# A change to a kernel

A Trainium2 kernel in raw Bass. Each change is traced through the code before it is run; then its result is given, and at the end why.

## The inputs

From the reference program:

~~~python
D_MODEL = 1024
BATCH = 1
SEQ = 2048
DEPTH = 1
DEC_BATCH = 8
DEC_SEQ = 8
PAST_LEN = 16384
PAGE_SIZE = 128
MIX_W = D_MODEL
N_HEADS_ATT = 8
N_KV_HEADS = 2
HEAD_DIM_ATT = 64
GQA_GROUP = N_HEADS_ATT // N_KV_HEADS
ATT_W = N_HEADS_ATT * HEAD_DIM_ATT
WINDOW = 128
ATT_BLOCK = WINDOW
NUM_BUCKETS = 32
MAX_DISTANCE = 128
N_HEADS_MLSTM = 4
DV_MLSTM = (MIX_W - ATT_W) // N_HEADS_MLSTM
DK_MLSTM = DV_MLSTM // 2
MLSTM_W = N_HEADS_MLSTM * DV_MLSTM
MLSTM_CHUNK = 64
D_FF = 4 * D_MODEL
EPS = 1e-6
SPLIT_SIZES = (ATT_W, N_KV_HEADS * HEAD_DIM_ATT, N_KV_HEADS * HEAD_DIM_ATT,
               N_HEADS_MLSTM * DK_MLSTM, N_HEADS_MLSTM * DK_MLSTM, MLSTM_W, MLSTM_W,
               2 * N_HEADS_MLSTM)
IN_COLS = sum(SPLIT_SIZES)
kernel_name = 'hymba_swa_sink_mlstm_decode_step'
_drawn_inputs = setup_inputs
def setup_inputs(seed: int = 0) -> dict:
    key = jax.random.key(seed)
    ks = jax.random.split(key, 24)
    f32 = jnp.float32
    nrm = lambda k, shape, scale: scale * jax.random.normal(k, shape, f32)
    win_cache = min(WINDOW, PAST_LEN)
    return {
        'x_prompt': nrm(ks[0], (BATCH, SEQ, D_MODEL), 1.0),
        'x_sample': nrm(ks[1], (DEC_BATCH, DEC_SEQ, D_MODEL), 1.0),
        'cache_k_win': nrm(ks[2], (DEPTH, DEC_BATCH, win_cache, N_KV_HEADS, HEAD_DIM_ATT), 1.0),
        'cache_v_win': nrm(ks[3], (DEPTH, DEC_BATCH, win_cache, N_KV_HEADS, HEAD_DIM_ATT), 1.0),
        'state_C': nrm(ks[4], (DEPTH, DEC_BATCH, N_HEADS_MLSTM, DK_MLSTM, DV_MLSTM), 0.3),
        'state_n': nrm(ks[5], (DEPTH, DEC_BATCH, N_HEADS_MLSTM, DK_MLSTM), 0.3),
        'state_m': 1.0 + nrm(ks[6], (DEPTH, DEC_BATCH, N_HEADS_MLSTM), 0.5),
        'rel_bias': nrm(ks[7], (NUM_BUCKETS, N_HEADS_ATT), 0.5),
        'norm_mix': 1.0 + nrm(ks[8], (DEPTH, D_MODEL), 0.02),
        'w_in': nrm(ks[9], (DEPTH, D_MODEL, IN_COLS), D_MODEL ** -0.5),
        'b_gates': jnp.concatenate([nrm(ks[10], (DEPTH, N_HEADS_MLSTM), 0.1),
                                    3.0 + nrm(ks[11], (DEPTH, N_HEADS_MLSTM), 0.1)], axis=-1),
        'attn_sinks': nrm(ks[12], (DEPTH, N_HEADS_ATT), 0.5),
        'norm_attn_out': 1.0 + nrm(ks[13], (DEPTH, ATT_W), 0.02),
        'norm_mlstm_out': 1.0 + nrm(ks[14], (DEPTH, MLSTM_W), 0.02),
        'w_out': nrm(ks[15], (DEPTH, MIX_W, D_MODEL), MIX_W ** -0.5),
        'norm_mlp': 1.0 + nrm(ks[16], (DEPTH, D_MODEL), 0.02),
        'w_up': nrm(ks[17], (DEPTH, D_MODEL, D_FF), D_MODEL ** -0.5),
        'w_down': nrm(ks[18], (DEPTH, D_FF, D_MODEL), D_FF ** -0.5),
        'norm_final': 1.0 + nrm(ks[19], (D_MODEL,), 0.02),
    }
def setup_inputs(seed=0):
    import zlib
    import numpy as np
    out = dict(_drawn_inputs(seed))
    spreads = {}
    factors = {'attn_sinks': 8.0,
     'norm_attn_out': 5.334,
     'norm_mlstm_out': 5.588,
     'norm_mlp': 3.784,
     'norm_final': 2.839}
    for name, (base, spread) in spreads.items():
        noise = np.random.default_rng([zlib.crc32(name.encode()), seed]).standard_normal(out[name].shape)
        drawn = base * np.exp(spread * noise) if base else spread * noise
        out[name] = __import__('jax').numpy.asarray(drawn.astype(out[name].dtype))
    for name, factor in factors.items():
        out[name] = (out[name] * factor).astype(out[name].dtype)
    return out
~~~

## The kernel

This version passes the check below. Parts that the changes do not touch are left out, as marked.

~~~python
import math
from contextlib import ExitStack
import concourse.bass as bass
from concourse import mybir
F32 = mybir.dt.float32
F32R = mybir.dt.float32r
ALU = mybir.AluOpType
ACT = mybir.ActivationFunctionType
AX_X = mybir.AxisListType.X
P = 128
D = 1024
KT = D // P
SEQ = 2048
DECB, DECT = 8, 8
NS = DECB * DECT
H, KVH, DH = 8, 2, 64
GQ = H // KVH
WIN = 128
HM, DK, DV = 4, 64, 128
FF = 4 * D
NBUCKET = 32
EPS = 1e-6
LEAST = -3e38
MASKED = -1e30
C_QA, C_KA, C_VA, C_QM, C_KM, C_VM = 0, 512, 640, 768, 1024, 1280
C_END = 2312
NQ = 4
TQ = SEQ // NQ
BLK = TQ // P
TMAX = TQ + NS
FM_TILES = [(0, 1), (2, 3), (4,), (5, 6), (7,), (8,)]
FM_COLS = [C_QA, C_QA + 256, C_KA, C_QM, C_KM, C_KM + P]
N_FM = 9
TMW = 290
N_TM, N_OP, OPW = 4, 4, 256
FC = 512
NC = FF // FC
U_F, U_T, U_O, U_M = 0, 6, 10, 14
UNITS = U_M + 4 * NC
PIECES = 2 * UNITS
RAW = 2
UNIT_BUFS = 2
WMAX = KT * TMW
def unit_of(u):
    if u < U_T:
        return "F", u, P * len(FM_TILES[u])
    if u < U_O:
        return "T", u - U_T, TMW
    if u < U_M:
        return "O", u - U_O, OPW
    return "M", u - U_M, 256
def dmas_of(u):
    return 2 if u == U_T else 1
LANDED, _n = [], [0] * RAW
for _p in range(PIECES):
    _n[_p % RAW] += dmas_of(_p // 2)
    LANDED.append(_n[_p % RAW])
LANDED_PER = list(_n)
S_IN = 16 * (1 + 16 + 3 + 4 + 32)
PER_VEC, PER_ACT = 124, 12
class Signal:
    def __init__(self, sem, per, first=0):
        self.sem, self.per, self.first = sem, per, first
        self.n = 0
    newest = None
    def by(self, ins, k=1):
        ins.then_inc(self.sem, k)
        self.n += k
        Signal.newest = (self, self.n)
        return self.n
    @staticmethod
    def settle(eng, q):
        sig, n = Signal.newest
        sig.wait(eng, q, n)
    def wait(self, eng, q, n):
        v = q * self.per + n + self.first
        if isinstance(v, int) and v <= 0:
            return
        eng.wait_ge(self.sem, v)
def tokens_of(last):
    if last:
        return TMAX, [(j, P) for j in range(BLK)] + [(BLK, NS)], [(0, TMAX // 2), (TMAX // 2, TMAX // 2)]
    return TQ, [(j, P) for j in range(BLK)], [(0, TQ)]
MLP_HEAD = [("U", 0)]
MLP_BODY = 3
MLP_TAIL = [("U", NC - 1), ("D", NC - 2), ("D", NC - 1)]
def hymba_layer(nc, x_prompt, x_sample, cache_k_win, cache_v_win, state_C, state_n, state_m, rel_bias,
# ... lines 88 to 92 left out
    with ctx:
        def sb(name, shape, dt=F32, where=ctx):
            return where.enter_context(nc.sbuf_tensor(name, shape, dt))
        raw = [sb(f"w_raw{s}", [P, WMAX // 2]) for s in range(RAW)]
        w_hi = [sb(f"w_hi{b}", [P, WMAX], F32R) for b in range(UNIT_BUFS)]
        w_lo = [sb(f"w_lo{b}", [P, WMAX], F32R) for b in range(UNIT_BUFS)]
# ... lines 99 to 115 left out
        PT = sb("PT", [P, 4, 4 * P])
        st = sb("st", [P, 160])
# ... lines 118 to 133 left out
        DT = sb("DT", [P, HM, P], where=phase)
        ST = sb("ST", [P, HM, P], where=phase)
# ... lines 136 to 150 left out
        def flat(t):
            return t[(slice(None),) * len(t.shape)].rearrange("p a b c -> p (a b c)" if len(t.shape) == 4 else "p a b -> p (a b)")
# ... lines 153 to 156 left out
        s_bias = flat(bias)[:, 0:768].rearrange("p (n k) -> p n k", n=4)
        ckT = flat(bias)[:, 1024:2048].rearrange("p (b c) -> p b c", b=DECB)
        qIm = flat(bias0).rearrange("p (b i t) -> p b i t", b=DECB, i=2)
        Cs = vm[:, 0:BLK, :, :].rearrange("p j h e -> p (j h) e")
        omf = flat(om)
        cv = omf[:, 0:1024].rearrange("p (b c) -> p b c", b=DECB)
        qs = omf[:, 1024:1280].rearrange("p (b h t) -> p b h t", b=DECB, h=GQ)
        osn = omf[:, 1280:1536]
        osg = omf[:, 1536:1792].rearrange("p (h t) -> p h t", h=GQ)
        smask = omf[0:NS, 1792:1984].rearrange("p (n t) -> p n t", n=3)
        ofseq = omf[0:NS, 1984:1992]
        zs = slice(TQ, TMAX)
        ps = [ctx.enter_context(nc.psum_tensor(f"ps{b}", [P, 512], F32)) for b in range(8)]
        bias_dram = nc.dram_tensor("bias_rows", [H, P, 3 * P], F32, kind="Internal").ap()
        def signal(name, per, first=0):
            return Signal(ctx.enter_context(nc.semaphore(name)), per, first)
        const_in = signal("const_in", 0)
        setup = signal("setup", 0)
        bias_row = signal("bias_row", 0)
        bias_sb = signal("bias_sb", 0)
        bias_out = signal("bias_out", 0)
        bias_in = signal("bias_in", 0)
        w_landed = [signal(f"w_landed{s}", 16 * LANDED_PER[s]) for s in range(RAW)]
        w_high = signal("w_high", PIECES)
        w_split = signal("w_split", PIECES, RAW)
        x_in = [signal(f"x_in{j}", 16 * (j < BLK)) for j in range(BLK + 1)]
        ssq = signal("ssq", 3 * BLK)
        var = signal("var", 3 + 2 * BLK)
        guess = signal("guess", 3 + 2 * BLK)
        normed = signal("normed", 2 * BLK)
        turned = signal("turned", 4 * BLK)
        gained = signal("gained", 6 * BLK)
        high = signal("high", 6 * BLK)
        split = signal("split", 6 * BLK)
        fm_out, fm_read = signal("fm_out", N_FM), signal("fm_read", N_FM)
        swapped = signal("swapped", 32)
        tm_out, tm_read = signal("tm_out", 4 * BLK), signal("tm_read", 4 * BLK)
        op_out, op_read = signal("op_out", 4 * BLK), signal("op_read", 4 * BLK)
        up_out, up_read = signal("up_out", 4 * NC), signal("up_read", 4 * NC)
        u_sq = signal("u_sq", 4 * NC)
        u_high, u_split = signal("u_high", 4 * NC), signal("u_split", 4 * NC)
        dn_out, dn_read = signal("dn_out", 2 * BLK * NC), signal("dn_read", 2 * BLK * NC)
        y_made = signal("y_made", BLK)
        y_out = [signal(f"y_out{j}", 16 * 2) for j in range(2)]
        fin_out = signal("fin_out", 0)
        f_abs, l_one, lf_ok = signal("f_abs", 1), signal("l_one", 1), signal("lf_ok", 1)
        g_rows, r_rows, g_cols, c_cols = signal("g_rows", 1), signal("r_rows", 1), signal("g_cols", 1), signal("c_cols", 3)
        sc_out, sc_read = signal("sc_out", 2 * BLK), signal("sc_read", H * BLK)
        negmax, sumexp, es_arg, es_ok = signal("negmax", BLK), signal("sumexp", H * BLK), signal("es_arg", BLK), signal("es_ok", BLK)
        p_ok = signal("p_ok", H * BLK)
        pt_out, pt_vec, pt_act = signal("pt_out", 4 * BLK), signal("pt_vec", 2 * BLK), signal("pt_act", 2 * BLK)
        o_out, o_sq, o_sum, o_ss = signal("o_out", BLK), signal("o_sq", BLK), signal("o_sum", BLK), signal("o_ss", BLK)
        m_out, m_add, ib_ok, d_ok = signal("m_out", BLK), signal("m_add", BLK), signal("ib_ok", BLK), signal("d_ok", BLK)
        s_out, s_ok = signal("s_out", BLK), signal("s_ok", BLK)
        k_out, kw_ok = signal("k_out", BLK), signal("kw_ok", BLK)
        qi_ok, n_out, n_read = signal("qi_ok", BLK), signal("n_out", BLK), signal("n_read", BLK)
        c_out, c_ok = signal("c_out", BLK), signal("c_ok", BLK)
        e_o = signal("e_o", BLK)
        h_ok, h_sq, hn_ok, h_out = signal("h_ok", BLK), signal("h_sq", BLK), signal("hn_ok", BLK), signal("h_out", BLK)
        carried = signal("carried", 2)
        (s_in, s_bias0, s_abs, s_lone, s_lf, s_rows, s_rowsok, s_rrows, s_cols, s_ccols, s_kout, s_kok, s_qin, s_sout, s_nmax, s_sum,
         s_esa, s_esok, s_mout, s_ib, s_dadd, s_d, s_tout, s_k2, s_st, s_q, s_kw, s_eo, s_h, s_hsq, s_hn, s_hout,
         s_p_ok, s_ptout, s_ptv, s_pta, s_o, s_os, s_on, s_osq, s_osum, s_oss, s_kwm, s_c, s_cok, s_new, s_res, s_nst) = (
            signal("s_" + n, 0) for n in (
                "in bias0 abs lone lf rows rowsok rrows cols ccols kout kok qin sout nmax sum "
                "esa esok mout ib dadd d tout k2 st q kw eo h hsq hn hout "
                "p_ok ptout ptv pta o os on osq osum oss kwm c cok new res nst").split())
        bias_ps, setup0, bias0_ok, vec_end = signal("bias_ps", 0), signal("setup0", 0), signal("bias0_ok", 1), signal("vec_end", 0)
        kwin_ps, kwin_ok = signal("kwin_ps", 0), signal("kwin_ok", 0)
        vec = signal("vec", PER_VEC)
        act = signal("act", PER_ACT)
        bucket = bias[0:NBUCKET + 1, 0:2, :].rearrange("p a b -> p (a b)")[:, 0:3 * P]
        bias_by_distance = bias[0:H, 2:4, :].rearrange("p a b -> p (a b)")[:, 0:3 * P]
        rel_rows = bias[0:NBUCKET + 1, 4, 0:H]
        def unit_shape(u):
            kind, i, w = unit_of(u)
            return (4, 512) if kind == "M" and mlp_unit(i)[0] == "D" else (KT, w)
        def mlp_unit(m):
            order = MLP_HEAD + [(k, c) for i in range(MLP_BODY) for k, c in (("U", 2 * i + 1), ("D", 2 * i), ("U", 2 * i + 2), ("D", 2 * i + 1))] + MLP_TAIL
            kind, c = order[m // 2]
            return kind, c, m % 2
        every = [v for v in locals().values() if isinstance(v, Signal)]
        chunk_parity = {}
        kinds = MLP_HEAD + [(k, c) for i in range(MLP_BODY) for k, c in (("U", 2 * i + 1), ("D", 2 * i), ("U", 2 * i + 2), ("D", 2 * i + 1))] + MLP_TAIL
        for n, (kind, c) in enumerate(kinds):
            chunk_parity[U_M + 2 * n] = chunk_parity[U_M + 2 * n + 1] = c % 2
        block = ctx.enter_context(nc.Block())
        @block.sync
        def _(sp):
            for dst, src in ((square[:, :, :], c_square),                              (bias[0:NBUCKET, 4, 0:H], rel_bias), (bucket, c_bucket),
                             (g_final[:, :], norm_final.partition_broadcast(P)),
                             (sink[:, :], attn_sinks[0, :].partition_broadcast(P)),
                             (bgate[:, :], b_gates[0, :].partition_broadcast(P))):
                sp.dma_start(dst, src).then_inc(const_in.sem, 16)
            with nc.allow_non_contiguous_dma("a few gains, one element a row"):
                for dst, g in ((gains[:, 0, :], norm_mix), (gains[:, 2, :], norm_mlp), (gains[:, 1, 0:4], norm_attn_out), (gains[:, 1, 4:8], norm_mlstm_out)):
                    sp.dma_start(dst, g[0, :].rearrange("(k p) -> p k", p=P)).then_inc(const_in.sem, 16)
            def load(q, p, src, shift=0):
                s = p % RAW
                w_split.wait(sp, q, p + 1 - RAW + shift)
                n = src.shape[1] * src.shape[2]
                dst = raw[s][:, 0:n].rearrange("p (a b) -> p a b", b=src.shape[2])
                sp.dma_start(dst, src).then_inc(w_landed[s].sem, 16)
            def mlp_piece(q, p, kind, c, half, k, shift=0):
                if kind == "U":
                    src = w_up[0, k * 512:(k + 1) * 512, bass.ds(c * FC + half * 256, 256)].rearrange("(a p) n -> p a n", p=P)
                else:
                    src = w_down[0, bass.ds(c * FC + k * 256, 256), half * 512:(half + 1) * 512].rearrange("(a p) n -> p a n", p=P)
                load(q, p, src, shift)
            def quarter(q):
                for u in range(U_M):
                    kind, i, w = unit_of(u)
                    for k in range(2):
                        p = 2 * u + k
                        r = slice(k * 512, (k + 1) * 512)
                        if kind == "F":
                            src = w_in[0, r, FM_COLS[i]:FM_COLS[i] + w]
                        elif kind == "O":
                            src = w_out[0, r, i * OPW:(i + 1) * OPW]
                        elif i:
                            c = C_VM + i * TMW - P
                            src = w_in[0, r, c:c + TMW]
                        else:
                            s = p % RAW
                            w_split.wait(sp, q, p + 1 - RAW)
                            dst = raw[s][:, 0:4 * TMW].rearrange("p (a b) -> p a b", b=TMW)
                            for a, b, c in ((0, P, C_VA), (P, TMW, C_VM)):
                                sp.dma_start(dst[:, :, a:b], w_in[0, r, c:c + b - a].rearrange("(a p) n -> p a n", p=P)).then_inc(w_landed[s].sem, 16)
                            continue
                        load(q, p, src.rearrange("(a p) n -> p a n", p=P))
                p = 2 * U_M
                for m in range(2):
                    for k in range(2):
                        mlp_piece(q, p, "U", 0, m, k)
                        p += 1
                with sp.Fori(0, MLP_BODY) as i:
                    at = p
                    for kind, c in (("U", 2 * i + 1), ("D", 2 * i), ("U", 2 * i + 2), ("D", 2 * i + 1)):
                        for half in range(2):
                            for k in range(2):
                                mlp_piece(q, at, kind, c, half, k, 16 * i)
                                at += 1
                p += 16 * MLP_BODY
                for kind, c in MLP_TAIL:
                    for half in range(2):
                        for k in range(2):
                            mlp_piece(q, p, kind, c, half, k)
                            p += 1
# ... lines 305 to 307 left out
        def unit_used(eng, q, last, u, i):
            T, tiles, splits = tokens_of(last)
            NT, NN = len(tiles), len(splits)
# ... lines 311 to 317 left out
            else:
                kind, c, half = mlp_unit(n)
                if kind == "U":
                    up_out.wait(eng, q, 4 * NN * c + 2 * NN * (half + 1) + 8 * NN * i)
                else:
                    dn_out.wait(eng, q, 2 * NT * c + NT * (half + 1) + 4 * NT * i)
        def split_act(eng, q, last, u, k, i=0):
            p = 2 * u + k
            n = split_len(u)
            w_landed[p % RAW].wait(eng, q, 16 * LANDED[p] + 16 * 16 // RAW * i)
            if k == 0:
                before = u - UNIT_BUFS
                if u == 0 and not (isinstance(q, int) and q == 0):
                    unit_used(eng, q - 1, last, UNITS - 2, 0)
                elif u == 1:
                    dn_out.wait(eng, q, 0)
                elif before == U_M + 1 and not isinstance(i, int):
                    unit_used(eng, q, last, before, 0)
                    dn_out.wait(eng, q, 4 * len(tokens_of(last)[1]) * i)
                elif u > 1:
                    unit_used(eng, q, last, before, i)
            b = u % UNIT_BUFS
            w_high.by(eng.activation(w_hi[b][:, k * n:(k + 1) * n], raw[p % RAW][:, 0:n], ACT.Copy))
        def split_vec(eng, q, u, k, i=0):
            p = 2 * u + k
            n = split_len(u)
            b = u % UNIT_BUFS
            w_high.wait(eng, q, p + 1 + 16 * i)
            w_split.by(eng.tensor_tensor(w_lo[b][:, k * n:(k + 1) * n], raw[p % RAW][:, 0:n],
                                         w_hi[b][:, k * n:(k + 1) * n].bitcast(F32), ALU.subtract))
        def split_len(u):
            a, b = unit_shape(u)
            return a * b // 2
        def mlp_walk(eng, q, last, step):
            u = U_M
            for kind, c in MLP_HEAD:
                for half in range(2):
                    step(kind, c, half, u, 0)
                    u += 1
            with eng.Fori(0, MLP_BODY) as i:
                v = u
                for kind, c in (("U", 2 * i + 1), ("D", 2 * i), ("U", 2 * i + 2), ("D", 2 * i + 1)):
                    for half in range(2):
                        step(kind, c, half, v, i)
                        v += 1
            u += 8 * MLP_BODY
            for kind, c in MLP_TAIL:
                for half in range(2):
                    step(kind, c, half, u, 0)
                    u += 1
        def count_check(*names):
            for sig in names:
                assert sig.n == sig.per, (sig.sem.name, sig.n, sig.per)
            for sig in names:
                sig.n = 0
        def y_tile(j):
            return wide[:, 4 * (j % 2):4 * (j % 2) + 4, :].rearrange("p a b -> p (a b)")
        def xn_tile(j):
            return y_tile(j)
        def score_at(h):
            return 2 * (h % 2) + h // GQ, (h // 2) % 2 * 2 * P
        def turned_at(b):
            return b // 2 + 2 * (b % 2)
        def tmp_tile(n):
            return PT[:, n % 2, :]
        @block.gpsimd
        def _(pool):
            pool.wait_ge(bias_sb.sem, 1)
            pool.dma_start(bias_dram, bias_by_distance.unsqueeze(1).broadcast_to([H, P, 3 * P])).then_inc(bias_out.sem, 16)
            setup0.by(pool.memset(bias0[:, :, :], MASKED))
            pool.wait_ge(bias_out.sem, 16)
            for h in range(H):
# ... lines 390 to 399 left out
            QL = NQ - 1
            c_ok.wait(pool, QL, BLK)
            h_ok.wait(pool, QL, BLK)
            pt_out.wait(pool, QL, 4 * BLK)
            s_bias0.by(pool.memset(s_bias, MASKED))
            pool.dma_start(ck, cache_k_win[0].rearrange("b w g d -> w b (g d)")).then_inc(s_in.sem, 16)
            pool.dma_start(cv, cache_v_win[0].rearrange("b w g d -> w b (g d)")).then_inc(s_in.sem, 16)
            pool.dma_start(omf[0:NS, 1792:1992], c_sample).then_inc(s_in.sem, 16)
            with nc.allow_non_contiguous_dma("n, and short rows of the bias"):
# ... lines 409 to 430 left out
                for par in range(2):
                    rs = slice(par * DK, (par + 1) * DK)
                    pool.dma_start(C_sample[0].rearrange("b h d e -> (b h) d e").rearrange("(n g) d e -> g d n e", g=2)[par], Cs[rs, :, 0:DV]).then_inc(s_res.sem, 16)
                    pool.dma_start(n_sample[0].rearrange("b h d -> (b h) d").rearrange("(n g) d -> g d n", g=2)[par], Cs[rs, :, DV]).then_inc(s_res.sem, 16)
            vec_end.wait(pool, 0, 1)
            with nc.allow_non_contiguous_dma("a few state values"):
                for par in range(2):
# ... lines 438 to 444 left out
            pool.wait_ge(s_res.sem, 16 * 4)
            y_out[0].wait(pool, NQ - 1, 16 * 3)
            y_out[1].wait(pool, NQ - 1, 16 * 2)
        @block.scalar
        def _(eng):
            def exp(out, in_, **kw):
                return eng.activation(out, in_, ACT.Exp, **kw)
            def guess_rsqrt(q, n, v, y):
                var.wait(eng, q, n)
                t = act.by(eng.activation(y, v, ACT.Ln))
                act.wait(eng, q, t)
                guess.by(exp(y, y, scale=-0.5))
            def high_part(q, n, dst, src):
                gained.wait(eng, q, n)
                high.by(eng.activation(dst, src, ACT.Copy))
            def norm(q, tiles, base, which):
                NT = len(tiles)
                for j, R in tiles:
                    if which == 0:
                        x_in[j].wait(eng, q, 16)
                    elif which == 1:
                        op_read.wait(eng, q, 4 * NT)
                    else:
                        dn_read.wait(eng, q, 2 * NC * NT)
                    ssq.wait(eng, q, NT * which + j)
                    ssq.by(eng.activation(PT[0:R, 2:4, :].rearrange("p a b -> p (a b)"), x1[0:R, j, :], ACT.Square, accum_out=st[0:R, j:j + 1]))
                guess_rsqrt(q, which + 1 + (2 * NT if which else 0), st[:, 8:8 + BLK + 1], st[:, 16:16 + BLK + 1])
                if which == 2:
                    return
                for m in range(2 * NT):
                    j, R = tiles[m // 2]
                    k = 4 * (m % 2)
                    high_part(q, base + m + 1, a_hi[:, k:k + 4, j * P:j * P + R], tmp_tile(m)[:, 0:4 * R].rearrange("p (k t) -> p k t", k=4))
            def quarter(q, last):
                T, tiles, splits = tokens_of(last)
                NT, NN = len(tiles), len(splits)
                for sig in every:
                    sig.n = 0
                for j, R in tiles:
                    src = x_sample.rearrange("b t d -> (b t) d") if j == BLK else x_prompt[0, bass.ds(q * TQ + j * P, P), :]
                    y_made.wait(eng, q, 0)
                    eng.dma_start(x1[0:R, j, :], src).then_inc(x_in[j].sem, 16)
                up_out.wait(eng, q, 0)
                norm(q, tiles, 0, 0)
                dn_out.wait(eng, q, 0)
                o = 0
                for u in range(U_T):
# ... lines 492 to 517 left out
                for j in range(BLK):
# ... lines 519 to 541 left out
                    for b in (2, 3):
                        pt_out.wait(eng, q, 4 * j + b + 1)
                        pt_act.by(eng.activation(PT[:, b, :], ps[turned_at(b)][:, :], ACT.Copy))
                    o_out.wait(eng, q, j + 1)
                    o_sq.by(eng.activation(osq[:, :], ps[7][:, :], ACT.Square))
# ... lines 547 to 552 left out
                if not last:
                    bias0_ok.by(eng.activation(bias0[:, :, :], bias[:, :, 0:P], ACT.Copy))
                    carried.by(eng.activation(kk[:, :, 0:P], kk[:, :, TQ:TQ + P], ACT.Copy))
                    carried.by(eng.activation(vv[:, 0, :], vv[:, BLK, :], ACT.Copy))
                for u in range(U_O, U_M):
                    split_act(eng, q, last, u + 1, 0)
                    split_act(eng, q, last, u + 1, 1)
                norm(q, tiles, 4 * NT, 1)
                def step(kind, c, half, u, i):
# ... lines 562 to 565 left out
                    if kind == "U":
                        b = chunk_parity[u]
                        if not (isinstance(c, int) and c < 2):
                            dn_out.wait(eng, q, 2 * NT * (c - 1))
                        for t in range(2):
                            for s, (off, w) in enumerate(splits):
                                l = (half * 2 + t) * NN + s
                                o = 4 * NN * c + l
                                up_out.wait(eng, q, o + 1)
                                if not (isinstance(c, int) and c == 0 and l < 2):
                                    u_sq.wait(eng, q, o - 1)
                                    u_high.wait(eng, q, o - 1)
                                up_read.by(eng.activation(relu[:, l % 2, 0:w], ps[l % 4][:, 0:w], ACT.Relu))
                                up_read.wait(eng, q, o + 1)
                                u_high.by(eng.activation(u_hi[b][:, half * 2 + t, off:off + w], relu[:, l % 2, 0:w], ACT.Square))
                    if not end:
# ... lines 582 to 584 left out
                for j, R in tiles:
                    dst = y_sample.rearrange("b t d -> (b t) d") if j == BLK else y_prompt[0, bass.ds(q * TQ + j * P, P), :]
                    y_made.wait(eng, q, j + 1)
                    eng.dma_start(dst, y_tile(j)[0:R, :]).then_inc(y_out[j % 2].sem, 16)
            def sample_act():
                q, NT, cs, j = NQ - 1, BLK + 1, zs, BLK
# ... lines 591 to 615 left out
                for h in range(HM):
                    ins = exp(DT[0:NS, h, 0:NS], DT[0:NS, h, 0:NS], bias=cols[0:NS, 1, 0, h:h + 1])
                s_d.by(ins)
                s_nmax.wait(eng, 0, 1)
                for n in range(4):
                    s_sum.by(exp(s_p[:, n, :], s_p[:, n, :], bias=st[:, 64 + n:65 + n], accum_out=st[:, 72 + n:73 + n]))
                s_esa.wait(eng, 0, 1)
                s_esok.by(exp(st[:, 80:84], st[:, 80:84]))
                s_eo.by(exp(og[0:NS, :, :].rearrange("p h e -> p (h e)"), om[0:NS, BLK, :], scale=-1.0))
                s_ptout.wait(eng, 0, 2)
                pv = ps[1][:, :].rearrange("p (n k) -> p n k", n=2)
                eng.activation(s_pt[:, 2:4, 0:P], pv[:, :, 0:P], ACT.Copy)
                s_pta.by(eng.activation(s_pt[0:NS, 2:4, P:2 * P], pv[0:NS, :, P:2 * P], ACT.Copy))
                s_h.wait(eng, 0, 1)
                s_hsq.by(eng.activation(og[0:NS, :, :], hm[0:NS, :, :], ACT.Square))
                s_os.wait(eng, 0, 1)
                for h in range(H):
                    g, par = h // GQ, h % 2
                    eng.dma_start(osn[par * DH:(par + 1) * DH, (h // 2) * NS:(h // 2 + 1) * NS], osg[g * DH:(g + 1) * DH, h % GQ, :]).then_inc(s_on.sem, 16)
                s_on.wait(eng, 0, 16 * H)
                s_osq.by(eng.activation(osq[:, 0:4 * NS], osn[:, :], ACT.Square))
                high_part(q, 2 * NT + 2 * j + 1, a_hi[:, 0:4, cs], ogain[:, 0:4 * NS].rearrange("p (k t) -> p k t", k=4))
                guess_rsqrt(q, 1 + 2 * j + 1, st[0:NS, 96:97], st[0:NS, 97:98])
                guess_rsqrt(q, 1 + 2 * j + 2, st[0:NS, 104:108], st[0:NS, 108:112])
                high_part(q, 2 * NT + 2 * j + 2, a_hi[:, 4:8, cs], ogain[:, 0:4 * NS].rearrange("p (k t) -> p k t", k=4))
                s_res.wait(eng, 0, 16 * 4)
            split_act(eng, 0, False, 0, 0)
            split_act(eng, 0, False, 0, 1)
            with eng.Fori(0, NQ - 1) as q:
                quarter(q, False)
            count_check(act)
            quarter(NQ - 1, True)
        @block.vector
        def _(eng):
            def then(ins, q):
                vec.wait(eng, q, vec.by(ins))
            def tt(out, a, b, op):
                return eng.tensor_tensor(out, a, b, op)
            def refine(q, n, v, y, out, tmp):
                guess.wait(eng, q, n)
                then(tt(tmp, y, y, ALU.mult), q)
                then(tt(tmp, tmp, v, ALU.mult), q)
                then(eng.tensor_scalar(tmp, tmp, -0.5, 1.5, ALU.mult, ALU.add), q)
                then(tt(out, y, tmp, ALU.mult), q)
            def low_part(q, n, dst, src, hi):
                high.wait(eng, q, n)
                split.by(tt(dst, src, hi.bitcast(F32), ALU.subtract))
            def norm(q, tiles, base, which):
                NT = len(tiles)
                ssq.wait(eng, q, NT * (which + 1))
                var.by(eng.tensor_scalar(st[:, 8:8 + BLK + 1], st[:, 0:BLK + 1], 1.0 / D, EPS, ALU.mult, ALU.add))
                n = which + 1 + (2 * NT if which else 0)
                var.wait(eng, q, n)
                refine(q, n, st[:, 8:8 + BLK + 1], st[:, 16:16 + BLK + 1], st[:, 132:132 + BLK + 1], st[:, 140:140 + BLK + 1])
                if which == 2:
                    for j, R in tiles:
                        y_out[j % 2].wait(eng, q, 16 * (j // 2))
                        y_made.by(eng.scalar_tensor_tensor(y_tile(j)[0:R, :], x1[0:R, j, :], st[0:R, 132 + j:133 + j], g_final[0:R, :], ALU.mult, ALU.mult))
                    return
                def rows_normed(j, R):
                    if j >= 2:
                        turned.wait(eng, q, (2 * NT if which else 0) + 2 * (j - 1))
                    normed.by(eng.tensor_scalar(xn_tile(j)[0:R, :], x1[0:R, j, :], st[0:R, 132 + j:133 + j], None, ALU.mult))
                def low(m):
                    j, R = tiles[m // 2]
                    k = 4 * (m % 2)
                    s = slice(j * P, j * P + R)
                    low_part(q, base + m + 1, a_lo[:, k:k + 4, s], tmp_tile(m)[:, 0:4 * R].rearrange("p (k t) -> p k t", k=4), a_hi[:, k:k + 4, s])
                if which == 0:
                    y_out[0].wait(eng, q, 0)
                    y_out[1].wait(eng, q, 0)
                rows_normed(*tiles[0])
                rows_normed(*tiles[1])
                for m in range(2 * NT):
                    j, R = tiles[m // 2]
                    k = 4 * (m % 2)
                    turned.wait(eng, q, (2 * NT if which else 0) + m + 1)
                    b = 4 + m % 4
                    gain = gains[:, 2 if which else 0, k:k + 4].unsqueeze(2).broadcast_to([P, 4, R])
                    if m >= 2:
                        split.wait(eng, q, base + m - 1)
                    gained.by(tt(tmp_tile(m)[:, 0:4 * R].rearrange("p (k t) -> p k t", k=4), ps[b][:, 0:4 * R].rearrange("p (k t) -> p k t", k=4), gain, ALU.mult))
                    if m:
                        low(m - 1)
                    if m % 2 and m // 2 + 2 < NT:
                        rows_normed(*tiles[m // 2 + 2])
                low(2 * NT - 1)
            def tm_parts(i):
                a, b = i * TMW, (i + 1) * TMW
                ends = [(0, P, lambda j, s: vv[:, j + 1, s])]
                for h in range(HM):
                    ends.append((P * (h + 1), P * (h + 2), lambda j, s, h=h: vm[:, j, h, s]))
                ends += [(640, 1152, lambda j, s: om[:, j, s]), (1152, 1160, lambda j, s: gz[:, j, s])]
                for lo, hi, dst in ends:
                    if max(a, lo) < min(b, hi):
                        yield max(a, lo) - a, min(b, hi) - a, slice(max(a, lo) - lo, min(b, hi) - lo), dst
# ... lines 712 to 729 left out
            def stabilise(q, n, w, before, buffers, rel, out, ready):
                Mrow, grow, brow, _ = buffers
                then(tt(Mrow, Mrow, before, ALU.max), q)
                then(tt(rel, before, Mrow, ALU.subtract), q)
                then(eng.scalar_tensor_tensor(out(0), Mrow, -1.0, brow, ALU.mult, ALU.subtract), q)
                then(tt(out(32), grow, before, ALU.subtract), q)
                ready.by(tt(out(64), grow, Mrow[:, :, w - 1:w].broadcast_to([HM, n, w]), ALU.subtract))
            def prompt_gates(q):
                buffers = (Mrow, grow, brow, Mswap)
                gates(q, P, slice(0, BLK), BLK, P, buffers, f_abs, l_one, lf_ok, g_rows)
                then(eng.tensor_copy(mp[:, 0:1], mp[:, BLK:BLK + 1]), q)
                for j in range(BLK):
                    then(eng.scalar_tensor_tensor(mp[:, j + 1:j + 2], Mrow[:, j, P - 1:P], mp[:, j:j + 1], brow[:, j, P - 1:P], ALU.max, ALU.add), q)
                stabilise(q, BLK, P, mp[:, 0:BLK].unsqueeze(2).broadcast_to([HM, BLK, P]), buffers, Mrel[:, :, :], lambda r: rows[r:r + HM, :, :], r_rows)
# ... lines 744 to 837 left out
            def mix_block(q, NT, j):
                cs = slice(j * P, (j + 1) * P)
                if j:
                    pt_out.wait(eng, q, 4 * j)
                for h in range(H):
                    if h % GQ == 0:
# ... lines 844 to 876 left out
                n_out.wait(eng, q, j + 1)
                c_out.wait(eng, q, j + 1)
                for i in range(2):
                    ins = eng.scalar_tensor_tensor(Cst[:, i, :], Cst[:, i, :], ib[:, i, P - 1:P], ps[6][:, i * (DV + 1):(i + 1) * (DV + 1)], ALU.mult, ALU.add)
                c_ok.by(ins)
                num = [ps[4 + b][:, 0:2 * (DV + 1)].rearrange("p (h e) -> p h e", h=2) for b in range(2)]
                for b in range(2):
# ... lines 884 to 894 left out
                for b in range(2):
                    pt_out.wait(eng, q, 4 * j + b + 1)
                    if j and b == 0:
                        o_out.wait(eng, q, j)
                    pt_vec.by(eng.tensor_copy(PT[:, b, :], ps[turned_at(b)][:, :]))
                h_sq.wait(eng, q, j + 1)
                then(eng.tensor_reduce(st[:, 100:104], og[:, :, :], AX_X, ALU.add), q)
# ... lines 902 to 922 left out
            def quarter(q, last):
                T, tiles, splits = tokens_of(last)
                NT, NN = len(tiles), len(splits)
                for sig in every:
                    sig.n = 0
                norm(q, tiles, 0, 0)
                for u in range(U_T):
                    split_vec(eng, q, u + 1, 0)
                    split_vec(eng, q, u + 1, 1)
                dn_out.wait(eng, q, 0)
                then(eng.memset(vm[:, :, :, DV], 1.0), q)
                o = 0
# ... lines 935 to 945 left out
                prompt_gates(q)
                bias0_ok.wait(eng, q, 0)
                for j in range(BLK):
                    mix_block(q, NT, j)
# ... lines 950 to 965 left out
                def step(kind, c, half, u, i):
# ... lines 967 to 970 left out
                    if kind == "U":
                        b = chunk_parity[u]
                        def low(l, o, t, off, w):
                            u_high.wait(eng, q, o + 1)
                            u_split.by(tt(u_lo[b][:, half * 2 + t, off:off + w], usq[:, l % 2, 0:w], u_hi[b][:, half * 2 + t, off:off + w].bitcast(F32), ALU.subtract))
                        for t in range(2):
                            for s, (off, w) in enumerate(splits):
                                l = (half * 2 + t) * NN + s
                                o = 4 * NN * c + l
                                up_read.wait(eng, q, o + 1)
                                if not (isinstance(c, int) and c == 0 and l < 2):
                                    u_split.wait(eng, q, o - 1)
                                u_sq.by(tt(usq[:, l % 2, 0:w], relu[:, l % 2, 0:w], relu[:, l % 2, 0:w], ALU.mult))
                                u_sq.wait(eng, q, o + 1)
                                low(l, o, t, off, w)
                            if t == 0 and not end:
                                split_vec(eng, nq, nu, 1, i)
                    else:
                        dn_read.wait(eng, q, 2 * NT * c)
                        for n, (j, R) in enumerate(tiles):
                            o = 2 * NT * c + half * NT + n
                            dn_out.wait(eng, q, o + 1)
                            xs = x1[0:R, j, half * 512:half * 512 + 512]
                            dn_read.by(tt(xs, xs, ps[4 + n % 4][0:R, :], ALU.add))
                            if n == 1 and not end:
                                split_vec(eng, nq, nu, 1, i)
                mlp_walk(eng, q, last, step)
                norm(q, tiles, 0, 2)
            for t, v in ((mp, 0.0), (Cst, 0.0), (kk, 0.0), (vv, 0.0), (rows, 0.0), (st, 1.0), (gz, 0.0)):
                setup.by(eng.memset(t[(slice(None),) * len(t.shape)], v))
            const_in.wait(eng, 0, 16 * 10)
            setup.by(eng.tensor_scalar(nsink[:, :], sink[:, :], -1.0, None, ALU.mult))
            setup.by(eng.memset(bias[NBUCKET:NBUCKET + 1, 4, 0:H], MASKED))
            bias_ps.wait(eng, 0, 1)
            bias_sb.by(eng.tensor_copy(bias_by_distance, ps[0][0:H, 0:3 * P]))
            setup.wait(eng, 0, 9)
            bias_in.wait(eng, 0, 16 * H)
            setup0.wait(eng, 0, 1)
            eng.sem_inc(w_split.sem, RAW)
            split_vec(eng, 0, 0, 0)
            split_vec(eng, 0, 0, 1)
            with eng.Fori(0, NQ - 1) as q:
                quarter(q, False)
            count_check(vec)
            quarter(NQ - 1, True)
            vec_end.by(eng.tensor_copy(st[:, 150:151], st[:, 151:152]))
        @block.tensor
        def _(eng):
            def gemm(out, lhs, rhs, ks):
                last = ks[-1]
                for k in ks:
                    (lh, ll), (rh, rl) = lhs(k), rhs(k)
                    eng.matmul(out, lh, rh, start=(k == ks[0]), stop=False)
                    eng.matmul(out, lh, rl, start=False, stop=False)
                    ins = eng.matmul(out, ll, rh, start=False, stop=(k == last))
                return ins
            def w_at(u, k, a, n):
                b, w = u % UNIT_BUFS, unit_shape(u)[1]
                s = slice(k * w + a, k * w + a + n)
                return w_hi[b][:, s], w_lo[b][:, s]
            def a_at(k, off, n):
                return a_hi[:, k, off:off + n], a_lo[:, k, off:off + n]
            def unit_ready(q, u, i=0):
                w_split.wait(eng, q, 2 * (u + 1) + 16 * i)
            def turn(q, tiles, which):
                NT = len(tiles)
# ... lines 1037 to 1048 left out
            def mix_block(q, NT, j):
                cs = slice(j * P, (j + 1) * P)
                pt_vec.wait(eng, q, 2 * j)
                pt_act.wait(eng, q, 2 * j)
                if j:
                    var.wait(eng, q, 1 + 2 * j)
# ... lines 1055 to 1072 left out
                if j:
                    c_ok.wait(eng, q, j)
                else:
                    c_cols.wait(eng, q, 3)
# ... lines 1077 to 1080 left out
                s_ok.wait(eng, q, j + 1)
                c_ok.wait(eng, q, j)
                for h in range(HM):
                    i, par = h // 2, h % 2
# ... lines 1085 to 1090 left out
                for h in range(HM):
                    i, par = h // 2, h % 2
                    ins = eng.matmul(ps[6][par * DK:(par + 1) * DK, i * (DV + 1):(i + 1) * (DV + 1)], kw[:, h, :], vm[:, j, h, :], start=True, stop=True)
                c_out.by(ins)
                for b in range(4):
                    g, half = b // 2, b % 2
                    p_ok.wait(eng, q, H * j + GQ * (g + 1))
                    for hh in range(GQ):
                        ins = eng.transpose(ps[turned_at(b)][:, hh * P:(hh + 1) * P], wide[:, GQ * g + hh, half * P:(half + 1) * P], ident[:, :])
                    pt_out.by(ins)
                pt_vec.wait(eng, q, 2 * j + 2)
                pt_act.wait(eng, q, 2 * j + 2)
                for g in range(KVH):
                    for par in range(2):
# ... lines 1105 to 1114 left out
            def sample_pe():
                q, NT = NQ - 1, BLK + 1
                s_in.wait(eng, 0, S_IN)
                s_lf.wait(eng, 0, 1)
                c_ok.wait(eng, q, BLK)
                pt_vec.wait(eng, q, 2 * BLK)
                var.wait(eng, q, 1 + 2 * BLK)
                gained.wait(eng, q, 2 * NT + 2 * BLK)
# ... lines 1123 to 1203 left out
            def quarter(q, last):
                T, tiles, splits = tokens_of(last)
                NT, NN = len(tiles), len(splits)
                for sig in every:
                    sig.n = 0
                dn_read.wait(eng, q, 0)
                turn(q, tiles, 0)
                up_read.wait(eng, q, 0)
                o = 0
                for u in range(U_T):
# ... lines 1214 to 1243 left out
                swapped.wait(eng, q, 32)
                carried.wait(eng, q, 0)
                for j in range(BLK):
                    mix_block(q, NT, j)
                if last:
                    sample_pe()
                    var.wait(eng, q, 2 * NT)
                    kwin_ps.by(eng.transpose(ps[6][:, 0:P], kk[:, 0, TQ:TQ + P], ident[:, :]))
                pt_vec.wait(eng, q, 2 * BLK)
                var.wait(eng, q, 1 + 2 * NT)
                split.wait(eng, q, 4 * NT)
# ... lines 1255 to 1265 left out
                    kwin_ok.wait(eng, 0, 1)
                turn(q, tiles, 1)
                op_read.wait(eng, q, 4 * NT)
                def step(kind, c, half, u, i):
                    unit_ready(q, u, i)
                    b = chunk_parity[u]
                    if kind == "U":
                        for t in range(2):
                            for s, (off, w) in enumerate(splits):
                                l = (half * 2 + t) * NN + s
                                o = 4 * NN * c + l
                                if not (isinstance(c, int) and c == 0 and l < 4):
                                    up_read.wait(eng, q, o - 3)
                                ins = gemm(ps[l % 4][:, 0:w], lambda k: w_at(u, k, t * P, P), lambda k: a_at(k, off, w), range(KT))
                                up_out.by(ins)
                    else:
                        u_split.wait(eng, q, 4 * NN * (c + 1))
                        for n, (j, R) in enumerate(tiles):
                            o = 2 * NT * c + half * NT + n
                            if n < 4 and half == 0:
                                dn_read.wait(eng, q, 2 * NT * c)
                            else:
                                dn_read.wait(eng, q, o - (4 if n >= 4 else NT + n - (n + 4 if n + 4 < NT else n)) + 1)
                            ins = gemm(ps[4 + n % 4][0:R, :], lambda k: (u_hi[b][:, k, j * P:j * P + R], u_lo[b][:, k, j * P:j * P + R]), lambda k: w_at(u, k, 0, 512), range(4))
                            dn_out.by(ins)
                mlp_walk(eng, q, last, step)
            const_in.wait(eng, 0, 16 * 10)
            setup.wait(eng, 0, 9)
            bias_ps.by(eng.matmul(ps[0][0:H, 0:3 * P], rel_rows, bucket, start=True, stop=True))
            bias_sb.wait(eng, 0, 1)
            with eng.Fori(0, NQ - 1) as q:
                quarter(q, False)
            quarter(NQ - 1, True)
_INS = ['x_prompt', 'x_sample', 'cache_k_win', 'cache_v_win', 'state_C', 'state_n', 'state_m', 'rel_bias',
        'norm_mix', 'w_in', 'b_gates', 'attn_sinks', 'norm_attn_out', 'norm_mlstm_out', 'w_out', 'norm_mlp',
        'w_up', 'w_down', 'norm_final']
_OUTS = [(1, SEQ, D), (DECB, DECT, D), (1, 1, WIN, KVH, DH), (1, 1, WIN, KVH, DH), (1, 1, HM, DK, DV),
         (1, 1, HM, DK), (1, 1, HM), (1, DECB, WIN, KVH, DH), (1, DECB, WIN, KVH, DH),
         (1, DECB, HM, DK, DV), (1, DECB, HM, DK), (1, DECB, HM)]
def constants():
    import numpy as np
    i = np.arange(P)
    square = np.zeros((P, 5, P), np.float32)
    square[:, 0] = i[:, None] == i[None, :]
    square[:, 1] = i[:, None] <= i[None, :]
    square[:, 2] = -square[:, 1]
    square[:, 3] = np.where(i[:, None] <= i[None, :], 0.0, MASKED)
    square[:, 4] = 1.0
    bucket = np.zeros((NBUCKET + 1, 3 * P), np.float32)
    exact = NBUCKET // 2
    for n in range(3 * P):
        d = 2 * P - 1 - n
        if not 0 <= d <= WIN:
# ... lines 1319 to 1333 left out
def kernel(**inputs):
# ... lines 1335 to 1340 left out
    for name, a in [(n, inputs[n]) for n in _INS] + list(constants().items()):
        a = _np.ascontiguousarray(a)
        arrays[f"in_{name}_dram"] = a
        args.append(nc.dram_tensor(f"in_{name}_dram", a.shape, _mybir.dt.from_np(a.dtype), kind="ExternalInput").ap())
    for i, shape in enumerate(_OUTS):
        args.append(nc.dram_tensor(f"out_{i}_dram", shape, F32, kind="ExternalOutput").ap())
# ... lines 1347 to 1350 left out
~~~

## The check

Each version is built for the chip and then run in the instruction-level simulator with its race detector on. The run must end, and the outputs must be finite and agree with the reference within bounds. A version can fail by a data race, a semaphore race, a deadlock, NaN or inf, wrong values, a read of memory that it has not written, or a refusal by the build. The simulator fills memory that was never written with NaN and refuses most reads of bytes that still belong to an earlier tile.

## Change 1, to the kernel above

~~~diff
--- before.py
+++ after.py
@@ -180,7 +180,7 @@
         w_high = signal("w_high", PIECES)
         w_split = signal("w_split", PIECES, RAW)
         x_in = [signal(f"x_in{j}", 16 * (j < BLK)) for j in range(BLK + 1)]
-        ssq = signal("ssq", 3 * BLK)
+        ssq = signal("ssq", 3 * BLK, 1)
         var = signal("var", 3 + 2 * BLK)
         guess = signal("guess", 3 + 2 * BLK)
         normed = signal("normed", 2 * BLK)
@@ -192,28 +192,28 @@
         swapped = signal("swapped", 32)
         tm_out, tm_read = signal("tm_out", 4 * BLK), signal("tm_read", 4 * BLK)
         op_out, op_read = signal("op_out", 4 * BLK), signal("op_read", 4 * BLK)
-        up_out, up_read = signal("up_out", 4 * NC), signal("up_read", 4 * NC)
+        up_out, up_read = signal("up_out", 4 * NC, 1), signal("up_read", 4 * NC, 1)
         u_sq = signal("u_sq", 4 * NC)
         u_high, u_split = signal("u_high", 4 * NC), signal("u_split", 4 * NC)
-        dn_out, dn_read = signal("dn_out", 2 * BLK * NC), signal("dn_read", 2 * BLK * NC)
-        y_made = signal("y_made", BLK)
-        y_out = [signal(f"y_out{j}", 16 * 2) for j in range(2)]
+        dn_out, dn_read = signal("dn_out", 2 * BLK * NC, 1), signal("dn_read", 2 * BLK * NC, 1)
+        y_made = signal("y_made", BLK, 1)
+        y_out = [signal(f"y_out{j}", 16 * 2, 1) for j in range(2)]
         fin_out = signal("fin_out", 0)
         f_abs, l_one, lf_ok = signal("f_abs", 1), signal("l_one", 1), signal("lf_ok", 1)
         g_rows, r_rows, g_cols, c_cols = signal("g_rows", 1), signal("r_rows", 1), signal("g_cols", 1), signal("c_cols", 3)
         sc_out, sc_read = signal("sc_out", 2 * BLK), signal("sc_read", H * BLK)
         negmax, sumexp, es_arg, es_ok = signal("negmax", BLK), signal("sumexp", H * BLK), signal("es_arg", BLK), signal("es_ok", BLK)
         p_ok = signal("p_ok", H * BLK)
-        pt_out, pt_vec, pt_act = signal("pt_out", 4 * BLK), signal("pt_vec", 2 * BLK), signal("pt_act", 2 * BLK)
+        pt_out, pt_vec, pt_act = signal("pt_out", 4 * BLK), signal("pt_vec", 2 * BLK, 1), signal("pt_act", 2 * BLK, 1)
         o_out, o_sq, o_sum, o_ss = signal("o_out", BLK), signal("o_sq", BLK), signal("o_sum", BLK), signal("o_ss", BLK)
         m_out, m_add, ib_ok, d_ok = signal("m_out", BLK), signal("m_add", BLK), signal("ib_ok", BLK), signal("d_ok", BLK)
         s_out, s_ok = signal("s_out", BLK), signal("s_ok", BLK)
         k_out, kw_ok = signal("k_out", BLK), signal("kw_ok", BLK)
         qi_ok, n_out, n_read = signal("qi_ok", BLK), signal("n_out", BLK), signal("n_read", BLK)
-        c_out, c_ok = signal("c_out", BLK), signal("c_ok", BLK)
+        c_out, c_ok = signal("c_out", BLK), signal("c_ok", BLK, 1)
         e_o = signal("e_o", BLK)
         h_ok, h_sq, hn_ok, h_out = signal("h_ok", BLK), signal("h_sq", BLK), signal("hn_ok", BLK), signal("h_out", BLK)
-        carried = signal("carried", 2)
+        carried = signal("carried", 2, 1)
         (s_in, s_bias0, s_abs, s_lone, s_lf, s_rows, s_rowsok, s_rrows, s_cols, s_ccols, s_kout, s_kok, s_qin, s_sout, s_nmax, s_sum,
          s_esa, s_esok, s_mout, s_ib, s_dadd, s_d, s_tout, s_k2, s_st, s_q, s_kw, s_eo, s_h, s_hsq, s_hn, s_hout,
          s_p_ok, s_ptout, s_ptv, s_pta, s_o, s_os, s_on, s_osq, s_osum, s_oss, s_kwm, s_c, s_cok, s_new, s_res, s_nst) = (
@@ -221,7 +221,7 @@
                 "in bias0 abs lone lf rows rowsok rrows cols ccols kout kok qin sout nmax sum "
                 "esa esok mout ib dadd d tout k2 st q kw eo h hsq hn hout "
                 "p_ok ptout ptv pta o os on osq osum oss kwm c cok new res nst").split())
-        bias_ps, setup0, bias0_ok, vec_end = signal("bias_ps", 0), signal("setup0", 0), signal("bias0_ok", 1), signal("vec_end", 0)
+        bias_ps, setup0, bias0_ok, vec_end = signal("bias_ps", 0), signal("setup0", 0), signal("bias0_ok", 1, 1), signal("vec_end", 0)
         kwin_ps, kwin_ok = signal("kwin_ps", 0), signal("kwin_ok", 0)
         vec = signal("vec", PER_VEC)
         act = signal("act", PER_ACT)
@@ -241,6 +241,9 @@
         for n, (kind, c) in enumerate(kinds):
             chunk_parity[U_M + 2 * n] = chunk_parity[U_M + 2 * n + 1] = c % 2
         block = ctx.enter_context(nc.Block())
+        def give_first(eng, *signals):
+            for sig in signals:
+                eng.sem_inc(sig.sem, sig.first)
         @block.sync
         def _(sp):
             for dst, src in ((square[:, :, :], c_square),                              (bias[0:NBUCKET, 4, 0:H], rel_bias), (bucket, c_bucket),
@@ -639,6 +642,7 @@
                 guess_rsqrt(q, 1 + 2 * j + 2, st[0:NS, 104:108], st[0:NS, 108:112])
                 high_part(q, 2 * NT + 2 * j + 2, a_hi[:, 4:8, cs], ogain[:, 0:4 * NS].rearrange("p (k t) -> p k t", k=4))
                 s_res.wait(eng, 0, 16 * 4)
+            give_first(eng, ssq, up_read, pt_act, carried, bias0_ok, *y_out)
             split_act(eng, 0, False, 0, 0)
             split_act(eng, 0, False, 0, 1)
             with eng.Fori(0, NQ - 1) as q:
@@ -996,6 +1000,7 @@
                                 split_vec(eng, nq, nu, 1, i)
                 mlp_walk(eng, q, last, step)
                 norm(q, tiles, 0, 2)
+            give_first(eng, w_split, dn_read, y_made, pt_vec, c_ok)
             for t, v in ((mp, 0.0), (Cst, 0.0), (kk, 0.0), (vv, 0.0), (rows, 0.0), (st, 1.0), (gz, 0.0)):
                 setup.by(eng.memset(t[(slice(None),) * len(t.shape)], v))
             const_in.wait(eng, 0, 16 * 10)
@@ -1006,7 +1011,6 @@
             setup.wait(eng, 0, 9)
             bias_in.wait(eng, 0, 16 * H)
             setup0.wait(eng, 0, 1)
-            eng.sem_inc(w_split.sem, RAW)
             split_vec(eng, 0, 0, 0)
             split_vec(eng, 0, 0, 1)
             with eng.Fori(0, NQ - 1) as q:
@@ -1289,6 +1293,7 @@
                             ins = gemm(ps[4 + n % 4][0:R, :], lambda k: (u_hi[b][:, k, j * P:j * P + R], u_lo[b][:, k, j * P:j * P + R]), lambda k: w_at(u, k, 0, 512), range(4))
                             dn_out.by(ins)
                 mlp_walk(eng, q, last, step)
+            give_first(eng, up_out, dn_out)
             const_in.wait(eng, 0, 16 * 10)
             setup.wait(eng, 0, 9)
             bias_ps.by(eng.matmul(ps[0][0:H, 0:3 * P], rel_rows, bucket, start=True, stop=True))
~~~

### Trace

1. The diff in order:
 - `ssq` gets `first=1`. It is signalled by ScalarE and waited on by ScalarE and VectorE.
 - `up_out`, `up_read`, `dn_out`, `dn_read`, `y_made` and both `y_out` get `first=1`.
 - `pt_vec`, `pt_act`, `c_ok`, `carried` and `bias0_ok` get `first=1`.
 - A new helper `give_first` issues `eng.sem_inc(sig.sem, sig.first)`.
 - ScalarE gives `ssq, up_read, pt_act, carried, bias0_ok, *y_out` before its first `split_act`.
 - VectorE gives `w_split, dn_read, y_made, pt_vec, c_ok` before its setup memsets. Its old `eng.sem_inc(w_split.sem, RAW)`, which stood after the three setup waits, is removed.
 - TensorE gives `up_out, dn_out` before its const and setup waits.
 No buffer, bank, shape or index changes.

2. Is each new offset given exactly once? `wait` computes `q * self.per + n + self.first`. The changed signals are `ssq`, `up_out`, `up_read`, `dn_out`, `dn_read`, `y_made`, `y_out` (two), `pt_vec`, `pt_act`, `c_ok`, `carried` and `bias0_ok`. The three calls cover all of these, each once, plus `w_split` with its 2. `sig.n` is not touched by `give_first`, so `count_check(act)` and `count_check(vec)` see the same numbers.

3. Do the values work out? For `ssq` at q=0, j=0, the wait is 0+0+0+1 = 1, which is the given one. At j=1 it is 2, reached after the first square. At q=1 with per 12, j=0 waits for 13, which is 12 squares plus the one. In the last quarter `dn_read.wait(eng, q, 2 * NC * NT)` is 3·64+80+1 = 273. Before it there are 192 increments, 80 in that quarter, and the 1. The arithmetic agrees.

4. Can `y_out` mix an engine increment with DMA increments? ScalarE gives 1 to each, and ScalarE later issues the output DMAs itself, so the 1 precedes all 16s on one queue. At q=0, j=0 VectorE waits for 1, and at j=2 for 17, one full DMA. Pool finally waits for 3·32+48+1 = 145 on `y_out[0]` (3 output DMAs in the last quarter, 2 in each earlier one) and 3·32+32+1 = 129 on `y_out[1]`. The Trainium skill asks that a DMA semaphore be 0 at first DMA use and be waited on at multiples of 16; here it is 1 and the waits are 16k+1. The threshold 16k+1 is still reached only with the full count of DMA k, so the number is sound. Whether a builder check objects, no printed line shows.

5. Can a wait come before its gift in a cycle? Each gift stands at the head of its engine's stream, ahead of every wait there. No engine waits before giving, so there is no deadlock from this. `y_made.wait(eng, q, 0)` in ScalarE now waits for 1, which VectorE gives at its start.

6. The moved `w_split` increment. What did its old place order? VectorE formerly ran the seven memsets, `const_in.wait`, the `nsink` and `MASKED` writes, the bias copy, `setup.wait(eng, 0, 9)`, `bias_in.wait`, `setup0.wait`, and only then gave `w_split` its 2. `load` on SP waits `p + 1 - RAW + shift` plus first 2, so piece 0 waits for 1 and piece 1 for 2. SP therefore began weight loads only after setup, and ScalarE's `w_landed` wait in `split_act` inherited that order.

7. With the gift at the head, SP may load pieces 0 and 1 into `raw[0]` and `raw[1]` at once. Are those bytes used in setup? The printed setup uses `bias`, `bias0`, `sink`, `bgate`, `gains` and `square` among others, none of them `raw`. The weight buffers themselves are safe: `split_vec` still follows `w_high`, and piece 2 waits for 3, which needs VectorE's first subtraction.

8. What else did ScalarE get from that chain? Its stream from the start is: `give_first`; `split_act(eng, 0, False, 0, 0)` and the same for k=1; then `quarter`. In `split_act`, u=0 with integer q=0 has no `unit_used` wait, so only `w_landed[0]` at 16 and `w_landed[1]` at 16 are met. Those come from SP loads that depend on the early gift of 2 alone.

9. In `quarter` at q=0, ScalarE then meets `y_made` at 1 (VectorE's gift, before its memsets), issues the x DMAs, meets `up_out` at 1 (TensorE's gift, before TensorE's `setup.wait`), and enters `norm(q, tiles, 0, 0)`. There it waits `x_in[0]` for 16, its own DMA, and `ssq` for 1, its own gift. Next it runs
 `ssq.by(eng.activation(..., ACT.Square, accum_out=st[0:R, j:j + 1]))`.
 This writes `st[:, 0:1]`, then columns 1, 2 and 3.

10. Who else writes those bytes? VectorE's setup list contains `(st, 1.0)`, and `t[(slice(None),) * len(t.shape)]` is all 160 columns on 128 partitions. Its completion raises `setup`. Does ScalarE wait on `setup` anywhere before the square? None of the printed lines of its stream from the top of the main body through `norm` does: `split_act`, the head of `quarter` and `norm` are all printed. The first VectorE result it takes after the memset is `var`, in `guess_rsqrt`, after all four squares.

11. Could one of the gifts carry the memset? `give_first` on VectorE stands before the loop of memsets, so seeing 1 on `y_made` or 2 on `w_split` says nothing about the sixth memset. Before the change, `setup.wait(eng, 0, 9)` preceded the `w_split` gift, and `w_landed` then ordered the memset before the squares. That edge is gone. The Trainium skill says engines run in parallel and synchronise only through semaphores, so the write of 1.0 and the write of the sums are unordered. In time the memset probably finishes first, because ScalarE waits for DMAs; that is likelihood, not an order.

12. Other setup targets: `kk`, `vv`, `rows`, `gz` and `mp` are first touched by others after `norm`, which passes through `var` and VectorE's program order. TensorE keeps its own `setup.wait`. So `st` columns 0 to 3 are the exposed bytes.

13. Weighing: offsets and gifts balance, and no cycle appears. The `y_out` offset is a small doubt at the build. The lost order between the `st` memset and ScalarE's `accum_out` writes holds on every schedule as a missing edge, and a race detector should report it in the first quarter. The forecast is a data race.

Verdict before the run: it fails with a data race (chance of passing: 7 in 100).

### Result

The version failed with a data race.

~~~text
RaceCondition: Single-core race (core 0)
WRITE(st) without proper synchronization with prior op WRITE(st) which is DVE instruction #6, but this WRITE is only synchronized with DVE instructions through #0.
Prior Instruction I-2669 : DVE Memset out=[dt.float32@st_set:[[160, 128], [1, 160]]] mode=Const constant=1065353216  update:S[setup]++1
Current Instruction I-865 : ACT Activation wait:S[ssq]>=R[Activation_tmp_862] out=[dt.float32@PT_set+1024:[[2048, 128], [1, 1024]], dt.float32@st_set:[[160, 128], [1, 1]]] in=[dt.float32@x1_set:[[5120, 128], [1, 1024]], 0, 1, 0] func=ActivationFunctionType.Square  update:S[ssq]++1
~~~

## Trying a fix

Steps 6, 10 and 11 found it. DVE #6, `I-2669`, is the `(st, 1.0)` memset; ACT `I-865` is the first `ACT.Square`, whose `accum_out` writes one column of `st`. VectorE's gifts must follow `setup.wait(eng, 0, 9)`, as the old `w_split` increment did, restoring that order.

~~~diff
--- before.py
+++ after.py
@@ -1001,5 +1001,4 @@
                 mlp_walk(eng, q, last, step)
                 norm(q, tiles, 0, 2)
-            give_first(eng, w_split, dn_read, y_made, pt_vec, c_ok)
             for t, v in ((mp, 0.0), (Cst, 0.0), (kk, 0.0), (vv, 0.0), (rows, 0.0), (st, 1.0), (gz, 0.0)):
                 setup.by(eng.memset(t[(slice(None),) * len(t.shape)], v))
@@ -1012,4 +1011,5 @@
             bias_in.wait(eng, 0, 16 * H)
             setup0.wait(eng, 0, 1)
+            give_first(eng, w_split, dn_read, y_made, pt_vec, c_ok)
             split_vec(eng, 0, 0, 0)
             split_vec(eng, 0, 0, 1)
~~~

Both the `w_landed` path and the direct wait on `y_made` now carry all nine `setup` increments to ScalarE before its squares. The new risk is a cycle, but VectorE's setup needs only SP's constants, TensorE's bias product and Pool's bias work, none of which waits for these gifts in the printed lines. Each offset is still given once. The mixed increments on `y_out` and the left-out waits leave a small doubt. Chance of passing: 91 in 100.

The patched version passed the check.

The pass confirms that VectorE's gifts after its setup waits restore the lost order; it was not run on a chip. The patch cures the fault. It gives up loading pieces 0 and 1 during setup, and VectorE's other gifts at the head of its stream. Moving only `y_made` behind the waits would also order the squares and keep that overlap; no run tested this. So the try's sentence that VectorE's gifts must follow `setup.wait(eng, 0, 9)` is too strong: one gift that ScalarE's squares depend on is enough for this order.

## Why change 1 failed

A start-of-stream gift orders nothing that its engine does later. The rule comes from the message and the Trainium skill: engines run in parallel and synchronise only through semaphores. Before the change, the setup waits ahead of `eng.sem_inc(w_split.sem, RAW)` protected the square through SP's loads. A chip could be harmed: a late memset would overwrite the sums with 1.0. That is not run, and the DMA waits make it unlikely.

The trace in hindsight. The forecast was right, and by the real cause. Steps 6, 9, 10 and 11 decided it, and they hold. Recounting 13, 273, 145, 129 and the piece waits 1, 2 and 3 confirms them. Step 12's claim about `kk`, `vv`, `rows`, `gz` and `mp` rests partly on left-out lines, and it omits `Cst`. Step 4's doubt about `y_out` starting at 1 is settled for the build and the simulator: the patched version keeps that offset. For a chip it stays open, since the Trainium skill asks for 0 at first DMA use.

To carry over. When an initial semaphore increment is moved ahead of setup work, follow every chain that started from it (here `w_split`, the SP load, `w_landed`, ScalarE) and check which setup writes it had ordered for engines with no wait of their own.
